# A change to a kernel

A Trainium2 kernel in raw Bass. Each change is traced through the code before it is run; then its result is given, and at the end why.

## The inputs

From the reference program:

~~~python
D_MODEL = 1024
BATCH = 1
SEQ = 512
DEPTH = 1
DEC_BATCH = 8
DEC_SEQ = 16
PAST_LEN = 256
CHUNK = 64
Q_BLOCK = 128
ROPE_THETA = 10000.0
EPS = 1e-6
RET_HEADS = 4
RET_DK = D_MODEL // RET_HEADS
RET_DV = 2 * RET_DK
RET_W_QK = RET_HEADS * RET_DK
RET_W_V = RET_HEADS * RET_DV
DIFF_HEADS = 8
DIFF_DH = D_MODEL // (2 * DIFF_HEADS)
DIFF_DV = 2 * DIFF_DH
DIFF_W_QK = DIFF_HEADS * 2 * DIFF_DH
DIFF_W_V = DIFF_HEADS * DIFF_DV
N_BRANCHES = 2
IN_COLS = 2 * RET_W_QK + 2 * RET_W_V + 2 * DIFF_W_QK + DIFF_W_V + N_BRANCHES * D_MODEL
N_GROUPS = 4
EXPERTS_PER_GROUP = 4
N_EXPERTS = N_GROUPS * EXPERTS_PER_GROUP
TOP_K = 2
D_EXPERT = 512
kernel_name = 'hybrid_retention_diffattn_hmoe_stream_step'
~~~

The reference program's inputs, by name, type and shape:

~~~text
x_prompt: float32 [1, 512, 1024]
x_sample: float32 [8, 16, 1024]
c_prompt: float32 [1, 1024]
c_sample: float32 [8, 1024]
cache_diff_k: float32 [1, 8, 256, 8, 128]
cache_diff_v: float32 [1, 8, 256, 8, 128]
state_ret: float32 [1, 8, 4, 256, 512]
w_ada: float32 [1, 1024, 6144]
b_ada: float32 [1, 6144]
norm1_g: float32 [1, 1024]
w_in: float32 [1, 1024, 11264]
diff_qnorm_g: float32 [1, 64]
diff_knorm_g: float32 [1, 64]
diff_lambda_q1: float32 [1, 64]
diff_lambda_k1: float32 [1, 64]
diff_lambda_q2: float32 [1, 64]
diff_lambda_k2: float32 [1, 64]
diff_subln_g: float32 [1, 128]
w_br_ret: float32 [1, 2048, 1024]
w_br_diff: float32 [1, 1024, 1024]
w_out: float32 [1, 1024, 1024]
norm2_g: float32 [1, 1024]
w_group: float32 [1, 1024, 4]
b_group: float32 [1, 4]
w_expert_router: float32 [1, 1024, 16]
b_expert: float32 [1, 16]
w1: float32 [1, 16, 1024, 512]
w3: float32 [1, 16, 1024, 512]
w2: float32 [1, 16, 512, 1024]
~~~

## The kernel

This version passes the check below. Parts that the changes do not touch are left out, as marked.

~~~python
import math
from contextlib import ExitStack
from typing import NamedTuple
import numpy as np
import concourse.bass as bass
from concourse import mybir
F32 = mybir.dt.float32
F32R = mybir.dt.float32r
I32 = mybir.dt.int32
BF16 = mybir.dt.bfloat16
ALU = mybir.AluOpType
ACT = mybir.ActivationFunctionType
AX = mybir.AxisListType.X
P = 128
D_MODEL = 1024
SEQ = 512
DEC_B = 8
DEC_L = 16
# ... lines 19 to 21 left out
NT = (SEQ + DEC_B * DEC_L) // P
NP_T = SEQ // P
KT = D_MODEL // P
RH, RDK, RDV = 4, 256, 512
DH, DDH, DDV = 8, 64, 128
# ... lines 27 to 48 left out
class Links:
    def __init__(self, eng, sem, base=0):
        self.eng, self.sem, self.base, self.n = eng, sem, base, 0
# ... lines 52 to 54 left out
    def sync(self):
        self.eng.wait_ge(self.sem, self.base + self.n)
# ... lines 57 to 96 left out
        before = [0] * NT
# ... lines 98 to 105 left out
def retention_order():
    pieces, banks, jobs = [], [], []
    five, four = range(NT), range(NP_T)
    ada = iter(range(16))
    def unit():
        u = next(ada)
# ... lines 112 to 134 left out
def phase_r(nc, io, K):
    NU = 16
    UW = W // 2
    UN = 2 * DEC_B
    NH = P // 32
    scoff = [0, 512, 896, 1152, 1280]
    o = retention_order()
    with ExitStack() as ctx:
        sem = lambda name: K.semaphore("r_" + name)
        many = lambda name, n: [sem(f"{name}{i}") for i in range(n)]
        raw, lo, hi = K.ring
        S = nc.alloc_sbuf_tensor_at("r_S", [P, 8, RDV], F32, offset=K.wts_at + 32768)
        ada_raw = [nc.alloc_sbuf_tensor_at("a_raw0", [P, KT, W], F32, offset=K.wts_at + 32768)]
        sb = Map(nc, K.phase_base, K.sbuf_end)
        K.acc_ret = sb("acc_ret", [P, NT, D_MODEL], F32)
        K.after_acc_ret = sb.at
# ... lines 151 to 168 left out
        uraw = sb("r_ada_raw", [P, KT, UW], F32)
# ... lines 170 to 172 left out
        mod = sb("r_mod", [P, 2, UW], F32)
# ... lines 174 to 178 left out
        st = sb("r_st", [P, 5, 8], F32)
        MR = 9 * 4 * D_MODEL // W
        parts = nc.alloc_sbuf_tensor_at("r_mod_parts", [P, NH, W], F32, offset=at_oT)
# ... lines 182 to 184 left out
        x = sa("a_x", [P, NT, D_MODEL], F32)
        at_xT = sa.at
        xT = sa("a_xT", [P, KT, NT * P], F32)
        sq = sa("a_sq", [P, D_MODEL], F32, at=at_xT)
        c10 = sa("a_c10", [10, D_MODEL], F32)
        mid = sa("a_mid", [P, KT, P], F32)
        modA = sa("a_mod", [P, 4 * W], F32)
        ada_raw += [sa(f"a_raw{i}", [P, KT, W], F32) for i in range(1, 4)]
        pj = K.pj
        sm = [ctx.enter_context(nc.psum_tensor(f"r_sm{i}", [P, W], F32)) for i in range(2)]
        X = ctx.enter_context(nc.psum_tensor("r_X", [P, W], F32))
        s_c, s_ident, s_sel, s_bias = map(sem, ("c_in", "ident_in", "sel_in", "bias_in"))
        x_in, a_in = many("x_in", NT), many("ada_in", 4)
# ... lines 198 to 203 stand in the diff
        pj_done, pj_free = sem("pj_done"), many("pj_free", NT)
        sm_done, sm_free = sem("sm_done"), many("sm_free", 2)
        x_done, x_free = sem("cross_done"), sem("cross_free")
        tab_in, rope_in, S_in, S_out, Sp_out = sem("tab_in"), sem("rope_in"), many("S_in", 2), many("S_out", 2), sem("Sp_out")
        u_in, m_out = sem("unit_in"), many("mod_parts_out", 2)
# ... lines 209 to 214 left out
        w_in, w_ada = io["w_in"][0], io["w_ada"][0]
# ... lines 216 to 230 left out
        def job_done(eng, *job):
            eng.wait_ge(sm_done, o.job[job] + 1)
        def job_taken(eng, *job):
            eng.wait_ge(sm_free[o.job[job] % 2], o.job[job] // 2 + 1)
        def job_bank(*job):
            return sm[o.job[job] % 2]
        def job_free(*job):
            return sm_free[o.job[job] % 2]
        def bank_done(eng, name, t):
            eng.wait_ge(pj_done, o.done[name, t])
        def bank_taken(eng, name, t):
            eng.wait_ge(pj_free[t], o.turn[name, t] + 1)
        def strip(u):
            return 2 * (u % 2) + u % 4 // 2
        def stream(u):
            return u // DEC_B, 2 * strip(u) + u % DEC_B // 4
        def place_of(u):
# ... lines 248 to 261 stand in the diff
                    sp.wait_ge(*uses[weights[n // 4 - 1], p])
                if name[:2] == "QK":
                    for c, col in enumerate((COL_RQ, COL_RK)):
                        src = w_in[p * 256:(p + 1) * 256, col + h * RDK:col + (h + 1) * RDK].rearrange("(k r) n -> r k n", k=2)
                        sp.dma_start(raw[:, p, :, c * RDK:(c + 1) * RDK], src).then_inc(loaded[p], 16)
                elif name[:2] == "BR":
# ... lines 268 to 271 left out
            def load_unit(u):
# ... lines 273 to 276 left out
                sp.dma_start(uraw[:], w_ada[:, unit_cols(u)].rearrange("(k p) n -> p k n", p=P)).then_inc(u_in, 16)
            parts_home = io["mods"][1].rearrange("s p d -> (s p d)")
            def send_unit(u):
                job_taken(sp, "AD", u)
                home = parts_home.rearrange("(p c) -> p c", p=P)
                sp.dma_start(home[:, u * UW:(u + 1) * UW], mod[:, u % 2]).then_inc(m_out[u % 2], 16)
            def load_parts():
# ... lines 284 to 287 left out
                home = parts_home.rearrange("(j p c) -> p j c", j=NH, c=W)
# ... lines 289 to 339 left out
            sp.dma_start(K.ident[:], io["ident"]).then_inc(s_ident, 16)
            for t in range(NP_T):
                sp.dma_start(x[:, t], io["x_prompt"][0, t * P:(t + 1) * P, :]).then_inc(x_in[t], 16)
            sp.dma_start(x[:, NP_T], io["x_sample"].rearrange("b l d -> (b l) d")).then_inc(x_in[NP_T], 16)
# ... lines 344 to 346 left out
            sp.dma_start(modA[P - 1:P].rearrange("o (i s c) -> o i s c", s=2, c=UW),
                         io["b_ada"][:, 0:4 * W].rearrange("o (s i c) -> o i s c", s=2, c=UW)).then_inc(s_bias, 16)
            load_piece("QK0", 0)
            for i in range(1, 4):
                load_ada(i)
                load_piece("QK0", i)
# ... lines 353 to 356 left out
            for i, name in enumerate(weights[1:]):
# ... lines 358 to 360 left out
                for p in range(4 if name != "DK0" else 3):
# ... lines 362 to 371 left out
                    elif was == "QK0":
# ... lines 373 to 463 left out
        def _(act):
# ... lines 465 to 468 left out
            cT = pj[4][:, 0:10 * KT].rearrange("p (k c) -> p k c", c=10)
            act.activation(cS[:, :, 0:9], cT[:, :, 0:9], ACT.Copy).then_inc(cT_taken, 1)
            act.activation(gT[:].unsqueeze(2), cT[:, :, 9:10], ACT.Copy).then_inc(cT_taken, 1)
            for t in range(NT):
                act.wait_ge(x_in[t], 16)
                if t:
                    act.wait_ge(sumsq_x, t)
                act.activation(sq[:], x[:, t], ACT.Square, accum_out=st[:, 0, t:t + 1]).then_inc(sumsq_x, 1)
# ... lines 477 to 487 stand in the diff
                    act.wait_ge(mod_zero, 1)
                act.activation(modA[0:105, i * W:(i + 1) * W], sm[i % 2][0:105], ACT.Copy).then_inc(mod_copied, 1)
            def hi_h(k):
                act.wait_ge(h_done, k + 1)
                act.activation(K.hT_hi[:, k], xT[:, k], ACT.Copy).then_inc(h_hi, 1)
            def split_hi(name, p):
                act.wait_ge(loaded[p], loads[name, p])
                act.activation(hi[:, p], raw[:, p], ACT.Copy).then_inc(hi_done, 1)
            def take(name, dst, func, done=None):
                for t in range(NT):
                    bank_done(act, name, t)
                    act.activation(dst(t), pj[t][:], func).then_inc(pj_free[t], 1)
            def take_unit(u):
# ... lines 501 to 503 left out
                act.activation(mod[:, u % 2], job_bank("AD", u)[:, 0:UW], ACT.Copy).then_inc(job_free("AD", u), 1)
            def squares(h, t):
                bank, base = (X, RH * 0) if t == NP_T else (pj[t], 0)
# ... lines 507 to 512 left out
                act.activation(S_sq[:], bank[:], ACT.Square, accum_out=st[:, 0, t:t + 1]).then_inc(sumsq, 1)
            def take_state(h, d):
                job_done(act, "S", h, d)
                if h:
                    act.wait_ge(Sp_out, 32 * h)
                act.activation(S_p[:, d], job_bank("S", h, d)[:], ACT.Copy).then_inc(job_free("S", h, d), 1)
            def take_oT(h, t):
# ... lines 520 to 528 stand in the diff
                    hi_h(k)
            u = 0
            for h in range(RH + 1):
                first = f"QK{h}" if h < RH else "GR0"
                if h:
# ... lines 534 to 536 left out
                    split_hi(b, 0)
# ... lines 538 to 540 left out
                    act.activation(st[:, 2, 0:NT], st[:, 1, 0:NT], ACT.Sqrt).then_inc(std_done, 1)
                    split_hi(b, 1)
                    take_oT(h - 1, 2)
                    take_oT(h - 1, 3)
                    split_hi(b, 2)
                    take_oT(h - 1, 4)
                if h < RH:
                    follow = f"BR{h - 1}" if h else "V0"
                    if h == 0:
                        for p in range(3):
                            split_hi("V0", p)
                    take(first, lambda t: qk[:, t].rearrange("p a c -> p (a c)"), ACT.Copy)
                    split_hi(follow, 3)
                else:
                    take(first, lambda t: qk[:, t].rearrange("p a c -> p (a c)"), ACT.Sigmoid)
                    split_hi(f"BR{h - 1}", 3)
                if h:
                    follow = f"V{h}" if h < RH else "GR1"
                    take_unit(u + 1)
                    split_hi(follow, 0)
                    split_hi(follow, 1)
                    take_unit(u + 2)
                    split_hi(follow, 2)
                    split_hi(follow, 3)
# ... lines 565 to 569 left out
                for p in range(3):
                    split_hi(f"G{h}", p)
                for t in range(NT):
                    bank_done(act, f"V{h}", t)
                    ins = act.activation(v[:, t], pj[t][:], ACT.Copy)
                    if t == NP_T:
                        if h:
                            act.wait_ge(vk_out, 128 * h)
                        ins = act.activation(v4_hi[:], pj[t][:], ACT.Copy)
                    ins.then_inc(pj_free[t], 1)
                split_hi(f"G{h}", 3)
                follow = f"QK{h + 1}" if h + 1 < RH else "GR0"
                for p in range(3):
                    split_hi(follow, p)
# ... lines 584 to 586 left out
                split_hi(follow, 3)
# ... lines 588 to 591 left out
            for p in range(3):
                split_hi("DQ0", p)
            take("GR1", lambda t: v[:, t], ACT.Sigmoid)
            split_hi("DQ0", 3)
            for p in range(3):
                split_hi("DK0", p)
        @block.vector
        def _(dve):
            links = Links(dve, link)
            dve.memset(cS[:], 0.0).then_inc(zeroed, 1)
            dve.wait_ge(sumsq_x, NT)
            dve.tensor_scalar(st[:, 1, 0:NT], st[:, 0, 0:NT], 1.0 / D_MODEL, EPS, ALU.mult, ALU.add).then_inc(var_x, 1)
# ... lines 604 to 614 stand in the diff
                dve.wait_ge(modT_done, i + 1)
                if i == 0:
                    dve.wait_ge(cT_taken, 2)
                dve.scalar_tensor_tensor(scl[:, ks], mT[:, 1], 1.0, bc(gT[:, ks].unsqueeze(2), [P, 2, 9]), ALU.add, ALU.mult) \
# ... lines 619 to 627 stand in the diff
                    dve.tensor_tensor(K.hT_lo[:, k], xT[:, k], K.hT_hi[:, k].bitcast(F32), ALU.subtract).then_inc(h_lo, 1)
                for k in (2 * i, 2 * i + 1):
                    tail = xT[:, k, SEQ:].rearrange("p (b l) -> p b l", l=DEC_L)
                    part = mid[:, k].rearrange("p (b l) -> p b l", l=DEC_L)
                    links(dve.tensor_tensor(part, tail, both(scl, k), ALU.mult))
                    dve.tensor_scalar(xT[:, k, 0:SEQ], xT[:, k, 0:SEQ], scl[:, k, 0:1], shf[:, k, 0:1], ALU.mult, ALU.add)
                    links.sync()
# ... lines 635 to 641 stand in the diff
                a = qk[:, t].rearrange("p a (e c) -> p (a e) c", e=2)
                cos = bc(rope[:, t, 0].unsqueeze(1), [P, 4, P])
                sin = bc(rope[:, t, 1].unsqueeze(1), [P, 4, P])
                t1 = tmp[:, 0].rearrange("p (a e c) -> p a e c", a=2, e=2)
                t2 = tmp[:, 1].rearrange("p (a e c) -> p a e c", a=2, e=2)
                ae = qk[:, t].rearrange("p a (e c) -> p a e c", e=2)
                n = h * NT + ROPE_ORDER.index(t)
# ... lines 649 to 669 left out
            def gated_o(h, t):
                dve.wait_ge(sumsq, h * NT + t + 1)
                if t < NP_T:
                    bank_taken(dve, f"G{h}", t)
                    dve.tensor_tensor(gate[:, t], pj[t][:], gate[:, t], ALU.mult).then_inc(pj_free[t], 1)
                else:
                    dve.tensor_tensor(gate[:, t], X[:], gate[:, t], ALU.mult).then_inc(x_free, 1)
            def lo_oT(h, t):
                dve.wait_ge(oT_hi_done, h * NT + t + 1)
                s = (slice(None), slice(None), slice(t * P, (t + 1) * P))
# ... lines 680 to 692 left out
            def add_branch(h, j, t):
                bank_done(dve, f"BR{h}" + "ab"[j], t)
                a = K.acc_ret[:, t, j * W:(j + 1) * W]
                if h == 0:
                    ins = dve.tensor_scalar(a, pj[t][:], st[:, 3, t:t + 1], None, ALU.mult)
                else:
                    ins = dve.scalar_tensor_tensor(a, pj[t][:], st[:, 3, t:t + 1], a, ALU.mult, ALU.add)
                ins.then_inc(pj_free[t], 1)
            dve.wait_ge(rope_in, 32)
            for h in range(RH + 1):
                if h:
# ... lines 704 to 708 left out
                    dve.tensor_scalar(st[:, 1, 0:NT], st[:, 0, 0:NT], 1.0 / RDV, EPS, ALU.mult, ALU.add).then_inc(var_done, 1)
# ... lines 710 to 712 left out
                    rsqrt_steps(dve, links, st[:, 3, 0:NT], st[:, 1, 0:NT], st[:, 2, 0:NT], st[:, 4, 0:NT])
# ... lines 714 to 745 left out
            for j, name in enumerate(("GR0", "GR1")):
                src = (qk[:].rearrange("p t a c -> p t (a c)"), v)[j]
                if j:
                    sum_parts()
                for t in range(NT):
# ... lines 751 to 753 left out
                    dve.tensor_tensor(a, a, src[:, t], ALU.mult).then_inc(fin, 1)
        @block.tensor
        def _(pe):
            pe.wait_ge(s_ident, 32)
            pe.wait_ge(silu_done, 1)
            for k in range(KT):
                last = pe.transpose(pj[4][:, 10 * k:10 * k + 10], c10[:, k * P:(k + 1) * P], K.ident[0:10, 0:10])
            last.then_inc(cT_done, 1)
# ... lines 762 to 775 stand in the diff
                pe.wait_ge(mod_copied, i + 1)
                pe.wait_ge(s_sel, 16)
                pe.wait_ge(s_bias, 16)
                if i >= 2:
                    pe.wait_ge(scaled, 2 * (i - 1))
                for a in range(4):
                    m = 4 * i + a
                    at = 36 * (i % 2) + 9 * a
                    last = pe.matmul(X[:, at:at + 9], modA[:, m * P:(m + 1) * P], sel[:, 0:9], start=True, stop=True)
# ... lines 785 to 802 stand in the diff
                if n >= 2:
                    pe.wait_ge(sm_free[n % 2], n // 2)
                return sm[n % 2]
            def project(name, stat_hi, stat_lo, between):
                parts = [("", range(KT))] if name[:2] != "BR" else [("a", range(4)), ("b", range(4))]
                for part, ks in parts:
                    for k in ks:
                        i = k + (4 if part == "b" else 0)
# ... lines 811 to 814 left out
                        if name == "QK0":
                            pe.wait_ge(h_lo, k + 1)
                        for t in range(NT):
                            if name == "QK0":
                                in_start(k, t)
                            if k == 0:
                                turn = o.turn[name + part, t]
                                if turn:
                                    pe.wait_ge(pj_free[t], turn)
                                if part:
                                    job_taken(pe, "O", int(name[-1]), t)
                            s = slice(t * P, (t + 1) * P)
                            last = mm3(pe, pj[t][:], stat_hi[:, k, s], stat_lo[:, k, s], hi[:, p, kk], lo[:, p, kk],
                                       k == 0, k == ks[-1])
                            if k == ks[-1]:
                                last.then_inc(pj_done, 1)
                        if kk and k != ks[-1]:
                            last.then_inc(used, 1)
            def unit(u):
                out = small("AD", u)
                pe.wait_ge(u_in, 16 * (u + 1))
                for k in range(KT):
                    j = k % NH
                    last = pe.matmul(out[32 * j:32 * j + 32, 0:UW], cS[:, k], uraw[:, k], start=(k < NH), stop=(k >= KT - NH))
                last.then_inc(sm_done, 1)
            def turn_qk(h, t):
                pe.wait_ge(roped, h * NT + ROPE_ORDER.index(t) + 1)
                out = small("T", h, t)
                for a in range(4):
                    last = pe.transpose(out[:, a * P:(a + 1) * P], qk[:, t, a // 2, (a % 2) * P:(a % 2 + 1) * P], K.ident[:])
                last.then_inc(sm_done, 1)
            def scores(h, j):
# ... lines 847 to 849 left out
                ke = slice(j * P, (j + 1) * P)
                qs = slice(j * P, SEQ) if j < NP_T else ke
# ... lines 852 to 855 left out
            def values(h, i):
# ... lines 857 to 859 left out
                for j in range(i + 1):
# ... lines 861 to 863 left out
                    last = pe.matmul(pj[i][:], scT[:, c:c + P], v[:, j], start=(j == 0), stop=(j == i))
# ... lines 865 to 893 left out
            def turn_o(h, t):
                if t < NP_T:
                    bank_taken(pe, f"AV{h}", t)
                else:
                    pe.wait_ge(x_free, h + 1)
                out = small("O", h, t)
                for a in range(4):
# ... lines 901 to 910 stand in the diff
            def in_qk(h, u, i):
                if i == 0:
                    unit(u)
                elif i == 1:
                    steps(h, 8)
# ... lines 916 to 938 left out
            def in_gate(h, i):
# ... lines 940 to 952 left out
                elif i == 5:
                    steps(h, 2)
                elif i == 6:
                    cross(h, 1)
                    steps(h, 4)
# ... lines 958 to 968 stand in the diff
                if h == 0:
                    project("QK0", *hT, lambda i: None)
                else:
                    project(f"QK{h}" if h < RH else "GR0", *hT, lambda i: in_qk(h - 1, u, i))
                    project(f"BR{h - 1}", oT_hi, oT_lo, lambda i: in_branch(u + 1, i))
# ... lines 974 to 994 left out
class Attention:
# ... lines 996 to 1014 left out
    def stream(self, h, after, every=4, count=DEC_B):
# ... lines 1016 to 1025 left out
    def rows_squared(self, h, a):
        t = h - STEPS * RING_GROUPS.index(("K0", "V0", "K1", "V1")[2 * self.i + a]) - 2
        return t // 2 if 0 <= t < 2 * NT and t % 2 == 0 else None
    def rows_turned(self, h, a):
        return self.turns[a].index(h) if h in self.turns[a] else None
    def out_turned(self, h):
        return self.out.index(h) if h in self.out else None
# ... lines 1033 to 1070 left out
class Experts:
    def __init__(self, nc, io, K, ctx, banks):
        self.io, self.K = io, K
        sem = lambda name: K.semaphore("m_" + name)
        many = lambda name, n: [sem(f"{name}{i}") for i in range(n)]
        base, hT, wt = K.phase_base, K.hT_at, K.wts_at
        piece = lambda name, at, dt=F32: nc.alloc_sbuf_tensor_at("m_" + name, [P, 2, W], dt, offset=at)
        row = lambda name, at: nc.alloc_sbuf_tensor_at("m_" + name, [P, D_MODEL], F32, offset=at)
# ... lines 1079 to 1092 left out
        self.xe = [sb(f"m_xe{i}", [P, D_MODEL], F32) for i in range(2)]
        self.ot = [nc.alloc_sbuf_tensor_at(f"m_ot{i}", [P, NT, P], F32R, offset=hT + 32768 + 4096 * i) for i in range(2)]
        sb = Map(nc, wt + 32768, wt + 49152)
        self.xT = [[sb(f"m_xT{i}_{n}", [P, KT, P], F32R) for n in ("hi", "lo")] for i in range(2)]
# ... lines 1097 to 1105 left out
        self.yst = [sb(f"m_yst{i}", [P, D_MODEL], F32) for i in range(2)]
        self.y_hi = [nc.alloc_sbuf_tensor_at(f"m_y_hi{i}", [P, D_MODEL], F32R, offset=base + 40960 + 4096 * i) for i in range(2)]
        self.y_lo = [nc.alloc_sbuf_tensor_at(f"m_y_lo{i}", [P, D_MODEL], F32R, offset=wt + 40960 + 4096 * i) for i in range(2)]
# ... lines 1109 to 1127 left out
        self.loaded0, self.hi0_done, self.lo0_done = many("first_loaded", 4), sem("first_hi_done"), sem("first_lo_done")
        self.loaded, self.hi_done, self.lo_done = many("loaded", RING), sem("hi_done"), sem("lo_done")
        self.used, self.rounds_done, self.posm_done = sem("pieces_used"), sem("rounds_done"), sem("places_done")
        self.oh_done, self.slots_done, self.slots_taken = map(sem, ("chosen", "slots_done", "slots_taken"))
        self.xe_zero, self.go, self.xe_in, self.consts, self.tok_done = sem("xe_zero"), sem("pool_goes_on"), many("xe_in", 2), sem("consts_in"), sem("tok_done")
# ... lines 1133 to 1135 left out
        self.y_taken, self.y_out, self.ci_done, self.gath = sem("y_taken"), many("y_out", 2), sem("rows_found"), many("gathered", NT)
# ... lines 1137 to 1141 left out
    def rounds(self, eng):
        eng.wait_ge(self.rounds_done, 1)
# ... lines 1144 to 1251 left out
    def run_act(self, act):
        R = self.rounds(act)
        with act.Fori(0, R) as r:
            def high_part(n):
# ... lines 1256 to 1260 left out
                act.activation(self.hi[self.slot(n)][:], self.raw[self.slot(n)][:], ACT.Copy).then_inc(self.hi_done, 1)
# ... lines 1262 to 1271 left out
            def take_y(e, j):
# ... lines 1273 to 1276 left out
                if i < 0:
                    act.activation(self.yst[e % 2][:, j * W:(j + 1) * W], self.Y[j][:], ACT.Copy).then_inc(self.y_taken, 1)
                else:
                    act.wait_ge(self.w_in, r * 32 + 32)
                    act.activation(self.y_hi[i][:, j * W:(j + 1) * W], self.Y[j][:], ACT.Copy, scale=self.w_slot[:, i, i:i + 1]).then_inc(self.y_taken, 1)
            def weigh_rows(t):
                act.wait_ge(self.gath[t], r * 32 + 32)
                act.activation(self.gx[0][t][:], self.gx[0][t][:], ACT.Copy, scale=self.wv[:, 0, t:t + 1]).then_inc(self.weighed, 1)
            def take_a(e):
                act.wait_ge(self.at_done, r * N_EXP + e + 1)
                act.activation(self.aT[e][0][:], self.AT[:].rearrange("p (k c) -> p k c", c=P), ACT.Copy).then_inc(self.at_hi, 1)
# ... lines 1288 to 1321 left out
    def run_dve(self, dve, R, places_of, shares, late_weights):
        kind = lambda t: 0 if t < NP_T else 1
        with dve.Fori(0, R) as r:
# ... lines 1325 to 1353 left out
            def take_x(e):
                for k in range(2):
                    s = slice(4 * k, 4 * k + 4)
                    dve.wait_ge(self.t_hi, r * (2 * N_EXP) + 2 * e + k + 1)
                    dve.tensor_tensor(self.xT[e % 2][1][:, s], self.T[k][:].rearrange("p (k c) -> p k c", c=P),
                                      self.xT[e % 2][0][:, s].bitcast(F32), ALU.subtract).then_inc(self.t_lo, 1)
# ... lines 1360 to 1439 left out
    def run_pe(self, pe):
        K = self.K
        R = self.rounds(pe)
        with pe.Fori(0, R) as r:
# ... lines 1444 to 1451 left out
            def stay_busy(n):
                for i in range(n):
                    pe.matmul(self.Y[1][:, 0:P], K.ident[:], K.ident[:], start=True, stop=True)
            def turn_x(e):
                pe.wait_ge(*self.rows_in(r, e))
                if e:
                    pe.wait_ge(self.t_lo, r * (2 * N_EXP) + 2 * e)
                for k in range(2):
                    for a in range(4):
                        c = (4 * k + a) // 2 * 2 * P + a % 2
                        last = pe.transpose(self.T[k][:, a * P:(a + 1) * P], self.xe[e % 2][:, c:c + 2 * P - 1:2], K.ident[:])
                    last.then_inc(self.t_done, 1)
# ... lines 1464 to 1549 left out
def phase_d(nc, io, K):
    HH = 4
# ... lines 1552 to 1556 left out
    with ExitStack() as ctx:
        sem = lambda name: K.semaphore("d_" + name)
        many = lambda name, n: [sem(f"{name}{i}") for i in range(n)]
# ... lines 1560 to 1594 left out
        st = sb("d_st", [P, 5, NT * 8], F32)
        so = sb("d_so", [P, 5, NT * HH], F32)
        sm = sb("d_sm", [P, 4, 8], F32)
# ... lines 1598 to 1610 left out
        K.h2 = sb("g_h2", [P, NT, D_MODEL], F32, at=base + 20480)
# ... lines 1612 to 1619 left out
        K.x1 = sb("g_x1", [P, NT, D_MODEL], F32)
        K.wgt = sb("g_wgt", [P, 2, NT], F32)
        K.rounds = sb("g_rounds", [P, 4], I32)
# ... lines 1623 to 1634 left out
        K.after_small = sb.at
# ... lines 1636 to 1641 left out
        pj = K.pj
        B = [ctx.enter_context(nc.psum_tensor(f"d_B{i}", [P, W], F32)) for i in range(3)]
        loaded, hi_done, lo_done, used = many("w_loaded", 4), sem("w_hi_done"), sem("w_lo_done"), sem("w_used")
        pj_done, pj_free = sem("pj_done"), many("pj_free", NT)
        done, free = sem("small_done"), many("small_free", 3)
        rope_in, lam_in, mask_in, mask_set = map(sem, ("rope_in", "lambda_in", "masks_in", "masks_set"))
        spilled, acc_in, kc_in, vc_in = sem("acc_ret_spilled"), sem("acc_ret_in"), sem("kc_in"), many("vc_in", 2)
# ... lines 1649 to 1654 left out
        o_loaded, o_hi_done, o_lo_done = many("out_w_loaded", 4), sem("out_w_hi_done"), sem("out_w_lo_done")
        x_in, gt1_in, mods_in, small_in = map(sem, ("x_in", "gt1_in", "mods_in", "small_in"))
# ... lines 1657 to 1685 left out
        def piece_used(eng, name, p):
            if p < 3:
                eng.wait_ge(used, 3 * group(name) + p + 1)
            else:
                bank_done(eng, name, NT - 1)
        def bank_done(eng, name, t):
            eng.wait_ge(pj_done, group(name) * NT + t + 1)
        def bank_taken(eng, name, t):
            eng.wait_ge(pj_free[t], (group(name) if name != "Q0" else -1) + 2)
        def job_done(eng, *job):
            eng.wait_ge(done, jobs.number[job] + 1)
        def job_taken(eng, *job):
            eng.wait_ge(free[jobs.bank[job]], jobs.turn[job] + 1)
# ... lines 1699 to 1709 left out
        def _(sp):
# ... lines 1711 to 1727 left out
            def send_rows(name, i, src, out):
                flat = lambda ap: ap.rearrange("l h d -> l (h d)")[:, i * W:(i + 1) * W]
                sp.dma_start(flat(io[f"o_{name}_p"][0, 0]).rearrange("(t p) c -> p t c", p=P), src[:, 0:NP_T]).then_inc(out, 16)
                sp.dma_start(flat(io[f"o_{name}_s"][0].rearrange("b l h d -> (b l) h d")), src[:, NP_T]).then_inc(out, 16)
# ... lines 1732 to 1745 left out
            for s in range(STEPS * len(DIFF_GROUPS)):
# ... lines 1747 to 1778 left out
                if name == "BR1" and m == 0:
                    load_out(2)
                    job_done(sp, "O", 1, NT - 1)
                    sp.dma_start(gt1[:, 0], bc(mod_rows[0:1, 0], [P, D_MODEL])).then_inc(gt1_in, 16)
                    for b in range(DEC_B):
                        sp.dma_start(gt1[b * DEC_L:(b + 1) * DEC_L, 1], bc(mod_rows[b + 1:b + 2, 0], [DEC_L, D_MODEL])).then_inc(gt1_in, 16)
                if name == "BR1" and m == 5:
                    load_out(3)
                    sp.dma_start(K.x1[:, 0:NP_T], io["x_prompt"][0].rearrange("(t p) d -> p t d", p=P)).then_inc(x_in, 16)
                    sp.dma_start(K.x1[:, NP_T], io["x_sample"].rearrange("b l d -> (b l) d")).then_inc(x_in, 16)
# ... lines 1789 to 1808 left out
            sp.dma_start(moe.gt2[:, 0], bc(mod_rows[0:1, 3], [P, D_MODEL])).then_inc(moe.gt2_in, 16)
            for b in range(DEC_B):
                sp.dma_start(moe.gt2[b * DEC_L:(b + 1) * DEC_L, 1], bc(mod_rows[b + 1:b + 2, 3], [DEC_L, D_MODEL])).then_inc(moe.gt2_in, 16)
# ... lines 1812 to 1852 left out
        def _(act):
            def split_hi(name, p):
                act.wait_ge(loaded[p], 16 * (group(name) + (p == 3)))
                act.activation(hi[:, p], raw[:, p], ACT.Copy).then_inc(hi_done, 1)
            def take_rows(i, a, t):
# ... lines 1858 to 1861 left out
                act.activation(rows[a][:, t], pj[t][:], ACT.Copy).then_inc(pj_free[t], 1)
# ... lines 1863 to 1870 left out
            def take(name, t, dst):
                bank_done(act, name, t)
                act.activation(dst[:, t], pj[t][:], ACT.Copy).then_inc(pj_free[t], 1)
# ... lines 1874 to 1890 left out
            def take_T(i, a, t):
# ... lines 1892 to 1894 left out
                act.activation((qT, kT)[a][i][:, :, t * P:(t + 1) * P], job_bank("T", i, a, t)[:].rearrange("p (h c) -> p h c", c=P),
                               ACT.Copy).then_inc(job_free("T", i, a, t), 1)
            def exps(i, u, m):
# ... lines 1898 to 1903 left out
                act.activation(exp_of(u, m)[:, 0:nk], job_bank("S", i, u, m)[:, 0:nk], ACT.Exp,
                               bias=sm[:, u % 4, 2 + m:3 + m], accum_out=sm[:, u % 4, 4 + m:5 + m]).then_inc(job_free("S", i, u, m), 1)
# ... lines 1906 to 1917 left out
            def take_keys(i, b):
                for k in range(2):
# ... lines 1920 to 1922 left out
                    act.activation(kcT[:, :, k * P:(k + 1) * P], job_bank("K", i, b, k)[:].rearrange("p (h c) -> p h c", c=P),
                                   ACT.Copy).then_inc(job_free("K", i, b, k), 1)
# ... lines 1925 to 1932 left out
            def take_O(i, t):
# ... lines 1934 to 1936 left out
                src = job_bank("O", i, t)[:]
                if t < NP_T:
                    act.activation(oT[i][0][:, :, t * P:(t + 1) * P], src.rearrange("p (h c) -> p h c", c=P), ACT.Copy).then_inc(oT_hi_done, 1)
                else:
                    act.activation(oT[i][0][:, :, SEQ:].rearrange("p h (j c) -> p h j c", c=32),
                                   src.rearrange("p (j h c) -> p h j c", h=HH, c=32), ACT.Copy).then_inc(oT_hi_done, 1)
            for t in range(NT):
                take_rows(0, 0, t)
            for s in range(STEPS * len(DIFF_GROUPS)):
# ... lines 1946 to 1960 left out
                if (name, m) in (("BR0", 17), ("BR1", 4), ("BR1", 9), ("BR1", 14)):
                    p = 0 if name == "BR0" else m // 5 + 1
                    act.wait_ge(o_loaded[p], 16)
                    act.activation(o_hi[:, p], o_raw[:, p], ACT.Copy).then_inc(o_hi_done, 1)
# ... lines 1965 to 1988 left out
            def take_merged(t):
                for a in range(2):
# ... lines 1991 to 1993 left out
                    act.activation(mT[t % 2][0][:, 4 * a:4 * a + 4], B[a][:].rearrange("p (k c) -> p k c", c=P), ACT.Copy).then_inc(m_hi, 1)
# ... lines 1995 to 2003 left out
            def take_h2(t, a):
# ... lines 2005 to 2007 left out
                act.activation(h2T[t % 2][:, 4 * a:4 * a + 4], turned_bank(t, a)[:].rearrange("p (k c) -> p k c", c=P), ACT.Copy).then_inc(h_taken, 1)
# ... lines 2009 to 2012 left out
            for t in range(NT):
# ... lines 2014 to 2024 left out
                if t < NP_T:
                    act.wait_ge(moe.loaded0[t], 16)
                    act.activation(moe.hi0[t][:], moe.raw0[t][:], ACT.Copy).then_inc(moe.hi0_done, 1)
# ... lines 2028 to 2036 left out
        def _(dve):
# ... lines 2038 to 2076 left out
            def rotate(i, a, t):
# ... lines 2078 to 2090 left out
                dve.tensor_tensor(x, x, bc(st[:, 3, t * 8:(t + 1) * 8].unsqueeze(2), [P, 8, DDH]), ALU.mult).then_inc(roped, 1)
# ... lines 2092 to 2110 left out
                dve.tensor_scalar(o[i][:, t, h * P:(h + 1) * P], job_bank("P", i, u)[:, 0:P], sm[:, u % 4, 6:7], None, ALU.mult) \
# ... lines 2112 to 2145 left out
            def lo_O(i, t):
                dve.wait_ge(oT_hi_done, i * NT + t + 1)
                src, his, los = job_bank("O", i, t)[:], oT[i][0], oT[i][1]
                if t < NP_T:
                    s = (slice(None), slice(None), slice(t * P, (t + 1) * P))
                    src, his, los = src.rearrange("p (h c) -> p h c", c=P), his[s], los[s]
                else:
                    src = src.rearrange("p (j h c) -> p h j c", h=HH, c=32)
                    his, los = (x[:, :, SEQ:].rearrange("p h (j c) -> p h j c", c=32) for x in (his, los))
                dve.tensor_tensor(los, src, his.bitcast(F32), ALU.subtract).then_inc(job_free("O", i, t), 1)
# ... lines 2156 to 2160 left out
            for s in range(STEPS * len(DIFF_GROUPS)):
# ... lines 2162 to 2209 left out
                if name == "BR1" and m == 0:
                    for t in range(NT):
                        bank_done(dve, "BR0", t)
                        dve.wait_ge(gate_done, t + 1)
                        dve.tensor_tensor(sg[:, t, 0:W], pj[t][:], sg[:, t, 0:W], ALU.mult).then_inc(pj_free[t], 1)
# ... lines 2215 to 2218 left out
            def merge(t):
                bank_done(dve, "BR1", t)
                dve.wait_ge(gate_done, t + 1)
                dve.tensor_tensor(sg[:, t, W:], pj[t][:], sg[:, t, W:], ALU.mult).then_inc(pj_free[t], 1)
# ... lines 2223 to 2230 left out
            def add_out(t, j):
# ... lines 2232 to 2235 left out
                dve.tensor_tensor(gated[:, j], pj[b][:], gt1[:, kind(t), half_of(j)], ALU.mult).then_inc(pj_free[b], 1)
# ... lines 2237 to 2239 left out
            def norm_x(t):
# ... lines 2241 to 2243 left out
                dve.tensor_scalar(gst[:, 2, c], gst[:, 4, c], 1.0 / D_MODEL, EPS, ALU.mult, ALU.add).then_inc(x1_var, 1)
# ... lines 2245 to 2258 left out
            dve.wait_ge(x_in, 32)
# ... lines 2260 to 2328 left out
        def _(pe):
# ... lines 2330 to 2340 left out
            def scores(i, u):
# ... lines 2342 to 2347 left out
                part = [slice(m * DDH, (m + 1) * DDH) for m in range(2)]
                for m in (1, 0):
                    pe.matmul(out[m][:, 0:nk], qT[i][part[m], h, t * P:(t + 1) * P], kT[i][part[m], h, 0:nk], start=True, stop=False)
                for m in (1, 0):
                    pe.matmul(out[m][:, nk - CHUNK:nk], mp[part[m], 0:P], mp[part[m], P:P + CHUNK], start=False, stop=True).then_inc(done, 1)
# ... lines 2353 to 2492 left out
            def stay_busy(n):
                for i in range(n):
                    pe.matmul(pj[3][:, 0:P], K.ident[:], K.ident[:], start=True, stop=True)
# ... lines 2496 to 2605 left out
    K = type("K", (), {})()
    K.sbuf_end = nc.sbuf_usable_end if not callable(nc.sbuf_usable_end) else nc.sbuf_usable_end()
# ... lines 2608 to 2610 left out
def program(nc, io, stop=None):
    with ExitStack() as ctx:
        K, sb = setup(nc)
# ... lines 2614 to 2616 left out
        K.semaphore = semaphore
        K.ident = sb("ident", [P, P], F32)
        K.g16 = sb("g16", [P, RH], F32)
        K.pj = [ctx.enter_context(nc.psum_tensor(f"pj{i}", [P, W], F32)) for i in range(NT)]
        K.wts_at = sb.at
        K.ring = (nc.alloc_sbuf_tensor_at("ring_raw", [P, 4, 2, W], F32, offset=K.wts_at),
                  nc.alloc_sbuf_tensor_at("ring_lo", [P, 4, 2, W], F32R, offset=K.wts_at),
                  nc.alloc_sbuf_tensor_at("ring_hi", [P, 4, 2, W], F32R, offset=K.wts_at + 16384))
        sb.at = K.hT_at = K.wts_at + 49152
        K.hT_hi = sb("hT_hi", [P, KT, NT * P], F32R)
        K.hT_lo = sb("hT_lo", [P, KT, NT * P], F32R)
        K.phase_base = sb.at
# ... lines 2629 to 2658 left out
~~~

## The check

Each version is built for the chip and then run in the instruction-level simulator with its race detector on. The run must end, and the outputs must be finite and agree with the reference within bounds. A version can fail by a data race, a semaphore race, a deadlock, NaN or inf, wrong values, a read of memory that it has not written, or a refusal by the build. The simulator fills memory that was never written with NaN and refuses most reads of bytes that still belong to an earlier tile.

## Change 1, to the kernel above

~~~diff
--- before.py
+++ after.py
@@ -198,6 +198,7 @@
         silu_done, zeroed, mod_zero, cT_done, cT_taken = map(sem, ("silu_done", "zeroed", "mod_zeroed", "cT_done", "cT_taken"))
         mod_done, mod_copied, modT_done = map(sem, ("mod_done", "mod_copied", "modT_done"))
         sumsq_x, var_x, std_x, rstd_x, xn_done, xT_done = map(sem, ("x_sumsq", "x_var", "x_std", "x_rstd", "xn_done", "xT_done"))
+        xn_dve = sem("xn_done_dve")
         xT_a, xT_d, scaled, h_done, h_hi, h_lo, link = map(
             sem, ("xT_taken_act", "xT_taken_dve", "scaled", "h_done", "hT_hi_done", "hT_lo_done", "dve_link"))
         loaded, hi_done, lo_done, used = many("w_loaded", 4), sem("w_hi_done"), sem("w_lo_done"), sem("w_used")
@@ -248,14 +249,20 @@
             return 2 * (u % 4 // 2) + u % DEC_B // 4, u % 2
         def unit_cols(u):
             return slice((4 * W) + u * UW, (4 * W) + (u + 1) * UW)
+        XT_ACT, XT_DVE = (0, 2, 4, 5, 6, 7, 8), (1, 3, 9)
+        XN_ACT, XN_DVE = (2, 4), (0, 1, 3)
+        def turned_x(eng, q):
+            eng.wait_ge(*((xT_a, XT_ACT.index(q) + 1) if q in XT_ACT else (xT_d, XT_DVE.index(q) + 1)))
         def quarter(q):
             return (slice(None), slice(4 * (q // NT), 4 * (q // NT) + 4), slice(q % NT * P, (q % NT + 1) * P))
         @block.sync
         def _(sp):
             def load_ada(i):
-                for part in range(2):
-                    src = w_ada[:, part * D_MODEL + i * UW:part * D_MODEL + (i + 1) * UW].rearrange("(k p) n -> p k n", p=P)
-                    sp.dma_start(ada_raw[i][:, :, part * UW:(part + 1) * UW], src).then_inc(a_in[i], 16)
+                for half in range(2):
+                    ks = slice(4 * half, 4 * half + 4)
+                    for part in range(2):
+                        src = w_ada[:, part * D_MODEL + i * UW:part * D_MODEL + (i + 1) * UW].rearrange("(k p) n -> p k n", p=P)
+                        sp.dma_start(ada_raw[i][:, ks, part * UW:(part + 1) * UW], src[:, ks]).then_inc(a_in[i], 16)
             def load_piece(name, p):
                 n, h = o.piece[name, p], int(name[-1])
                 if n >= 4:
@@ -477,11 +484,11 @@
             act.wait_ge(var_x, 1)
             act.activation(st[:, 2, 0:NT], st[:, 1, 0:NT], ACT.Sqrt).then_inc(std_x, 1)
             act.wait_ge(rstd_x, 1)
-            for t in range(3):
+            for t in XN_ACT:
                 act.activation(x[:, t], x[:, t], ACT.Copy, scale=st[:, 3, t:t + 1]).then_inc(xn_done, 1)
             def take_xT(q):
                 act.wait_ge(xT_done, q + 1)
-                act.activation(xT[quarter(q)], pj[q % 4][:].rearrange("p (k c) -> p k c", c=P), ACT.Copy).then_inc(xT_a, 1)
+                act.activation(xT[quarter(q)], pj[q % NT][:].rearrange("p (k c) -> p k c", c=P), ACT.Copy).then_inc(xT_a, 1)
             def take_mod(i):
                 act.wait_ge(mod_done, i + 1)
                 if i == 0:
@@ -520,9 +527,17 @@
                 job_done(act, "O", h, t)
                 act.activation(oT_hi[:, :, t * P:(t + 1) * P], job_bank("O", h, t)[:].rearrange("p (k c) -> p k c", c=P),
                                ACT.Copy).then_inc(oT_hi_done, 1)
-            for q in range(0, 2 * NT, 2):
+            take_xT(0)
+            take_mod(0)
+            take_xT(2)
+            split_hi("QK0", 0)
+            for q in (4, 5, 6):
                 take_xT(q)
-            for i in range(4):
+            hi_h(0)
+            for q in (7, 8):
+                take_xT(q)
+            hi_h(1)
+            for i in range(1, 4):
                 take_mod(i)
                 split_hi("QK0", i)
                 for k in (2 * i, 2 * i + 1):
@@ -604,11 +619,13 @@
             dve.wait_ge(std_x, 1)
             rsqrt_steps(dve, links, st[:, 3, 0:NT], st[:, 1, 0:NT], st[:, 2, 0:NT], st[:, 4, 0:NT])
             dve.sem_inc(rstd_x, 1)
-            for t in (3, 4):
-                dve.tensor_scalar(x[:, t], x[:, t], st[:, 3, t:t + 1], None, ALU.mult).then_inc(xT_d, 1)
-            for q in range(1, 2 * NT, 2):
+            for t in XN_DVE:
+                dve.tensor_scalar(x[:, t], x[:, t], st[:, 3, t:t + 1], None, ALU.mult).then_inc(xn_dve, 1)
+            def take_xT(q):
                 dve.wait_ge(xT_done, q + 1)
-                dve.tensor_copy(xT[quarter(q)], pj[q % 4][:].rearrange("p (k c) -> p k c", c=P)).then_inc(xT_d, 1)
+                dve.tensor_copy(xT[quarter(q)], pj[q % NT][:].rearrange("p (k c) -> p k c", c=P)).then_inc(xT_d, 1)
+            take_xT(1)
+            take_xT(3)
             def modulate(i):
                 ks = slice(2 * i, 2 * i + 2)
                 mT = X[:, 36 * (i % 2):36 * (i % 2) + 36].rearrange("p (s k c) -> p s k c", s=2, c=9)
@@ -619,9 +636,9 @@
                    .then_inc(scaled, 1)
                 dve.tensor_copy(shf[:, ks], mT[:, 0]).then_inc(scaled, 1)
                 dve.wait_ge(scaled, 2 * i + 2)
-                if i == 0:
-                    dve.wait_ge(xT_a, NT)
-                    dve.wait_ge(xT_d, NT + 2)
+                if i in (0, 2):
+                    for q in range(NT * i // 2, NT * i // 2 + NT):
+                        turned_x(dve, q)
                 both = lambda a, k: bc(a[:, k, 1:9].unsqueeze(2), [P, DEC_B, DEC_L])
                 def lo_h(k):
                     dve.wait_ge(h_hi, k + 1)
@@ -635,7 +652,9 @@
                     dve.tensor_tensor(tail, part, both(shf, k), ALU.add).then_inc(h_done, 1)
                 for k in (2 * i, 2 * i + 1):
                     lo_h(k)
-            for i in range(4):
+            modulate(0)
+            take_xT(9)
+            for i in range(1, 4):
                 modulate(i)
             def rotate(h, t):
                 bank_taken(dve, f"QK{h}", t)
@@ -762,14 +781,15 @@
             pe.wait_ge(cT_taken, 2)
             def stay_busy(n):
                 for i in range(n):
-                    pe.matmul(pj[4][:, 0:P], K.ident[:], K.ident[:], start=True, stop=True)
+                    pe.matmul(sm[1][:, 0:P], K.ident[:], K.ident[:], start=True, stop=True)
             stay_busy(36)
             def ada(i):
-                pe.wait_ge(a_in[i], 32)
                 if i >= 2:
                     pe.wait_ge(mod_copied, i - 1)
                 for k in range(KT):
                     j = k % NH
+                    if j == 0:
+                        pe.wait_ge(a_in[i], 32 + 8 * k)
                     last = pe.matmul(sm[i % 2][32 * j:32 * j + 32], cS[:, k], ada_raw[i][:, k], start=(k < NH), stop=(k >= KT - NH))
                 last.then_inc(mod_done, 1)
             def turn_mod(i):
@@ -785,18 +805,15 @@
                 last.then_inc(modT_done, 1)
             def turn_x(q):
                 t = q % NT
-                if t >= 3:
-                    pe.wait_ge(xT_d, t - 2)
+                if t in XN_ACT:
+                    pe.wait_ge(xn_done, XN_ACT.index(t) + 1)
                 else:
-                    pe.wait_ge(xn_done, t + 1)
-                if q >= 4:
-                    if q % 2:
-                        pe.wait_ge(xT_d, (q - 4) // 2 + 1 + 2)
-                    else:
-                        pe.wait_ge(xT_a, (q - 4) // 2 + 1)
+                    pe.wait_ge(xn_dve, XN_DVE.index(t) + 1)
+                if q >= NT:
+                    turned_x(pe, q - NT)
                 for a in range(4):
                     k = 4 * (q // NT) + a
-                    last = pe.transpose(pj[q % 4][:, a * P:(a + 1) * P], x[:, t, k * P:(k + 1) * P], K.ident[:])
+                    last = pe.transpose(pj[q % NT][:, a * P:(a + 1) * P], x[:, t, k * P:(k + 1) * P], K.ident[:])
                 last.then_inc(xT_done, 1)
             def small(*job):
                 n = o.job[job]
@@ -901,10 +918,9 @@
                     last = pe.transpose(out[:, a * P:(a + 1) * P], gate[:, t, a * P:(a + 1) * P], K.ident[:])
                 last.then_inc(sm_done, 1)
             def in_start(k, t):
-                if (k, t) == (0, 0):
-                    pe.wait_ge(xT_a, NT)
-                    pe.wait_ge(xT_d, NT + 2)
-                elif (k, t) in ADA_AT:
+                if k == 0:
+                    turned_x(pe, NT + t)
+                if (k, t) in ADA_AT:
                     ada(1 + ADA_AT.index((k, t)))
                 elif (k, t) in TURN_AT:
                     turn_mod(1 + TURN_AT.index((k, t)))
@@ -958,11 +974,15 @@
                 else:
                     steps(h, 6)
             ADA_AT, TURN_AT = ((0, 2), (2, 1), (3, 2)), ((1, 0), (2, 4), (4, 0))
-            for q in range(2 * NT):
+            turn_x(0)
+            turn_x(1)
+            ada(0)
+            turn_x(2)
+            turn_x(3)
+            turn_mod(0)
+            for q in range(4, 2 * NT):
                 turn_x(q)
-            ada(0)
-            turn_mod(0)
-            stay_busy(12)
+            stay_busy(6)
             hT = (K.hT_hi, K.hT_lo)
             u = 0
             for h in range(RH + 1):
~~~

### Trace

1. The diff, hunk by hunk.
- New semaphore `xn_dve`.
- `XT_ACT`, `XT_DVE` and `turned_x` map each of ten quarters to a count of `xT_a` or `xT_d`; `XN_ACT` and `XN_DVE` split the five tiles t between ACT and DVE.
- `load_ada` goes from two DMAs to four per `a_in[i]`, split by k half and by part.
- ACT normalises t = 2, 4. `take_xT` reads `pj[q % NT]`.
- ACT takes quarters 0, 2, 4, 5, 6, 7, 8, interleaved with `take_mod(0)`, `split_hi("QK0", 0)`, `hi_h(0)` and `hi_h(1)`.
- DVE normalises t = 0, 1, 3 under `xn_dve` and takes quarters 1, 3, then 9 after `modulate(0)`. `modulate` waits on quarters at i = 0 and i = 2.
- PE: `stay_busy` moves from `pj[4]` to `sm[1]`; `ada` waits on `a_in[i]` at k = 0 and k = 4.
- PE: `turn_x` uses five banks, `in_start` waits per bank at k = 0, and the opening order changes.

2. Normalised rows. ACT scales t = 2 then 4, so `xn_done` is 1 then 2, and `XN_ACT.index(t) + 1` gives 1 and 2. DVE scales 0, 1, 3, so `xn_dve` is 1, 2, 3, matching `XN_DVE`. The old two extra increments of `xT_d` are gone, and every printed wait on `xT_d` now goes through `turned_x`, without the +2. The counts agree.

3. Quarter counts. ACT issues 0, 2, 4, 5, 6, 7, 8, the order of `XT_ACT`, for values 1 to 7. DVE issues 1, 3, 9, for values 1 to 3. Each semaphore has one incrementing engine with a strict FIFO queue, so a value names one quarter.

4. Are the five banks reused safely? `turn_x(4)` writes `pj[4]`, where `cT` stood; PE has passed `pe.wait_ge(cT_taken, 2)`. `turn_x(5)` writes `pj[0]` after `xT_a >= 1`; `turn_x(6)` writes `pj[1]` after `xT_d >= 1`; 7 waits for `xT_a >= 2`, 8 for `xT_d >= 2`, 9 for `xT_a >= 3`. In QK0, bank t waits for quarter 5 + t: `xT_a` 4, 5, 6, 7 and `xT_d` 3. `in_start` stands before the matmul into `pj[t]`, so each reader is finished.

5. Does `stay_busy` in `sm[1]` disturb anything? The first 36 precede every printed use of `sm[1]`. The later 6 precede `ada(1)` at (0, 2), which starts its own groups with `start=(k < NH)`. `ada(0)` and its reader use `sm[0]`. ACT reads `sm[1]` only after `mod_done >= 2`, reached after both bursts. No conflict in that bank.

6. Is there a cycle at the start? PE does quarters 0 and 1, `ada(0)`, 2, 3, then `turn_mod(0)`, which waits for `mod_copied >= 1`. ACT does quarter 0, then `take_mod(0)`, which needs `mod_done` 1 from the earlier `ada(0)`. `mod_zero` is incremented in lines left out. PE then turns quarter 4 and onward. ACT takes 4, 5, 6 before `hi_h(0)`. DVE in `modulate(0)` needs `xT_a >= 3` and `xT_d >= 2`, both reachable. Its `lo_h(1)` needs `h_hi >= 2`, which ACT gives after quarters 7 and 8; those need banks 2 and 3, free after `xT_a` 2 and `xT_d` 2. Quarter 9 is then taken by DVE. PE at (0, 4) waits for `xT_d >= 3`, which needs nothing later from PE. No cycle.

7. Middle and last trips. k = 1 needs `h_lo` 2, from `modulate(0)`. `turn_mod(1)` at (1, 0) follows `ada(1)` at (0, 2), and feeds `h_lo` 3 and 4. `turn_mod(2)` at (2, 4) precedes k = 4, and `turn_mod(3)` at (4, 0) precedes k = 6. `ada(2)` waits for `mod_copied >= 1`, `ada(3)` for 2. The changed `elif` keeps those pairs, since k = 0 is now tested apart.

8. Is `xT` complete when modulated? Blocks k = 0..3 come from quarters 0 to 4, awaited at i = 0. Blocks 4..7 come from 5 to 9: `NT * 2 // 2` is 5, so i = 2 awaits 5 through 9. `sq` overlays the start of `xT`; DVE first writes there after `dve.wait_ge(sumsq_x, NT)`, and ACT follows its own waits on `var_x` and `rstd_x`. Covered.

9. The split load. `load_ada(i)` issues, with no wait between:
 - half 0, part 0: +16
 - half 0, part 1: +16
 - half 1, part 0: +16
 - half 1, part 1: +16

All four go to `a_in[i]`, final value 64. PE runs `if j == 0: pe.wait_ge(a_in[i], 32 + 8 * k)`; with NH = 4 that is 32 at k = 0 and 64 at k = 4. The slice bounds are right: half 0 covers k = 0..3 and half 1 covers k = 4..7.

10. Does 32 mean that half 0 has landed? The four DMAs can be in flight together. The Trainium skill's DMA page says that a DMA's semaphore counts up to 16 engines that finish independently, that completion is not FIFO per issuing engine, and that two in-flight DMAs sharing one semaphore can let an early wait pass on the later one's increments. Here a value of 32 could be 12 + 12 from half 0 and 4 + 4 from half 1. Issue from `sp` in order does not close this.

11. Does another line close it? Before the matmul at k = 0, PE has waits on `xn_dve`, `cT_taken`, `silu_done` and `s_ident`, none tied to these DMAs. The old `pe.wait_ge(a_in[i], 32)` was the full total of two DMAs, met by one set of increments only. The wait for 64 is full and sound. The wait for 32 is partial, for i = 0, 1, 2 and 3 alike. The four loads have separate semaphores, but the halves within each do not.

12. Other printed loads: `x_in` has one semaphore per tile, and `s_ident` at 32 and `rope_in` at 32 give no sign of partial use. They offer no protection for this one.

13. Weighing. The bank, quarter and modulation chains close. The fault is the partial wait of 32 on `a_in[i]` with 64 in flight. It is ambiguous by construction, and met at `ada(0)`, near the start. The same gap leaves the read of `ada_raw[0][:, 0:4]` unordered with its DMA, but the ambiguity is in the wait itself, so a semaphore race is the first expected report, with a data race as the next candidate. A pass would need the checker to treat DMAs from one queue as completing in order.

Verdict before the run: it fails with a semaphore race (chance of passing: 10 in 100).

### Result

The version failed with a semaphore race.

~~~text
SemaphoreRace: PE (I-2254) waits for semaphore $109 r_ada_in0 >= 32, which can be met by SP (I-109) (incremented it to 16), SP (I-110) (incremented it to 32) and also by SP (I-111) (incremented it to 48), SP (I-112) (incremented it to 64): on hardware the wait may pass after either.
~~~

## Trying a fix

Step 10 found this. `r_ada_in0` is `a_in[0]`; I-109 and I-110 are its half 0 DMAs, I-111 and I-112 its half 1 DMAs, and PE's I-2254 waits for 32 of 64. Each half needs its own semaphore, for all four loads.

~~~diff
--- before.py
+++ after.py
@@ -195,5 +195,5 @@
         X = ctx.enter_context(nc.psum_tensor("r_X", [P, W], F32))
         s_c, s_ident, s_sel, s_bias = map(sem, ("c_in", "ident_in", "sel_in", "bias_in"))
-        x_in, a_in = many("x_in", NT), many("ada_in", 4)
+        x_in, a_in = many("x_in", NT), many("ada_in", 8)
         silu_done, zeroed, mod_zero, cT_done, cT_taken = map(sem, ("silu_done", "zeroed", "mod_zeroed", "cT_done", "cT_taken"))
         mod_done, mod_copied, modT_done = map(sem, ("mod_done", "mod_copied", "modT_done"))
@@ -263,5 +263,5 @@
                     for part in range(2):
                         src = w_ada[:, part * D_MODEL + i * UW:part * D_MODEL + (i + 1) * UW].rearrange("(k p) n -> p k n", p=P)
-                        sp.dma_start(ada_raw[i][:, ks, part * UW:(part + 1) * UW], src[:, ks]).then_inc(a_in[i], 16)
+                        sp.dma_start(ada_raw[i][:, ks, part * UW:(part + 1) * UW], src[:, ks]).then_inc(a_in[4 * half + i], 16)
             def load_piece(name, p):
                 n, h = o.piece[name, p], int(name[-1])
@@ -790,5 +790,5 @@
                     j = k % NH
                     if j == 0:
-                        pe.wait_ge(a_in[i], 32 + 8 * k)
+                        pe.wait_ge(a_in[4 * (k // NH) + i], 32)
                     last = pe.matmul(sm[i % 2][32 * j:32 * j + 32], cS[:, k], ada_raw[i][:, k], start=(k < NH), stop=(k >= KT - NH))
                 last.then_inc(mod_done, 1)
~~~

Each of the eight semaphores now receives exactly two increments of 16, and each wait asks for all 32. With NH = 4, k = 0 selects half 0 and k = 4 selects half 1, so both reads stay ordered after their DMAs. Four more semaphores are the main new risk, because the allocator and its limit are left out. A left-out use of `a_in`, or a second fault behind the first, is less likely, as the other printed chains close. Chance of passing: 85 in 100.

The patched version passed the check.

The run confirms that one semaphore per half, each awaited at its full 32, removes the report, and that the allocator had room for four more semaphores. The patch cures the fault: both halves stay in flight together and `ada` still starts on half 0 alone. It gives up nothing of the change. The printed lines show no other place to mend. The patched version was not run on a chip.

## Why change 1 failed

The deciding rule is in the message and on the Trainium skill's DMA page: completion is not FIFO per issuing engine, and DMAs in flight on one semaphore can fill each other's count. Before the change, only two DMAs fed each `a_in[i]`, and the wait for 32 was their full total. On a chip, by the skill page's rule, the matmuls could read `ada_raw[i][:, 0:4]` before it landed and give wrong modulation values; not run.

The trace in hindsight. Steps 9 and 10 decided it, and they hold. Step 11 rightly found no other printed line tying PE to these DMAs. The message settles step 13's doubt: for this wait, the checker does not treat DMAs of one queue as completing in order.

The patched version keeps the quarter maps, the five banks and the `sm[1]` bursts unchanged, so the closures in steps 2 to 8 agree with its pass. The data race named as next candidate in step 13 is the same gap, and the patch closes it. Step 6 rested on left-out lines for `mod_zero`, and step 12 for the other increments of `s_ident` and `rope_in`.

To carry over. When a load is split into more DMAs so that a consumer can start early, add up all increments that can be in flight on the semaphore. A wait below that total does not identify which part landed, unless every increment that it does not count is ordered after the wait or after the increments that it counts. Parts that are in flight together and awaited separately are told apart safely by a semaphore each, awaited at its full count.
